# A change to a kernel

A Trainium2 kernel in raw Bass. Each change is traced through the code before it is run; then its result is given, and at the end why.

## The inputs

From the reference program:

~~~python
D_MODEL = 1024
BATCH = 1
SEQ = 512
DEPTH = 2
N_MIXERS = 2
N_POOL_GROUPS = 4
POOL_GROUP = D_MODEL // N_POOL_GROUPS
POOL_WINDOWS = (2, 4, 8, 16)
N_HEADS = 16
QK_NOPE = 64
QK_ROPE = 32
V_HEAD = 64
Q_LORA = D_MODEL // 4
KV_LORA = D_MODEL // 8
ROPE_THETA = 10000.0
D_FF = 11 * D_MODEL // 4
Q_BLOCK = 128
EPS = 1e-6
N_MOD = 9
N_POOL_LAYERS = (DEPTH + 1) // 2
N_MLA_LAYERS = DEPTH // 2
ATTN_SCALE = (QK_NOPE + QK_ROPE) ** -0.5
HEAD_DIM = 64
SB_HEADS = 8
SB_WIDTH = SB_HEADS * HEAD_DIM
NSA_HEADS = 8
NSA_KV_HEADS = 2
NSA_GROUP = NSA_HEADS // NSA_KV_HEADS
NSA_WIDTH = NSA_HEADS * HEAD_DIM
NSA_KV_WIDTH = NSA_KV_HEADS * HEAD_DIM
NSA_BRANCHES = 3
CMP_LEN = 32
CMP_STRIDE = 16
CMP_HIDDEN = 256
SEL_BLOCK = 64
SEL_TOP_N = 8
WINDOW = 512
NORM_EPS = 1e-6
FORCED_BONUS = 1e4
NEG_INF = -1e30
N_IN = 4 * SB_WIDTH + NSA_WIDTH + 6 * NSA_KV_WIDTH + NSA_BRANCHES * NSA_HEADS + NSA_WIDTH + 2 * D_MODEL
_drawn_inputs = setup_inputs
def setup_inputs(seed=0):
    out = dict(first_inputs(seed))
    for name, value in second_inputs(seed + 1).items():
        if name != "x":
            out[name + "_2"] = value
    return out
def setup_inputs(seed=0):
    import zlib
    import numpy as np
    out = dict(_drawn_inputs(seed))
    spreads = {}
    factors = {'pool_b': 3.956,
     'mla_q_norm': 6.183,
     'norm_g_2': 8.0,
     'q_norm_g_2': 8.0,
     'k_norm_g_2': 8.0,
     'cmp_pe_2': 8.0,
     'cmp_b1_2': 8.0}
    for name, (base, spread) in spreads.items():
        noise = np.random.default_rng([zlib.crc32(name.encode()), seed]).standard_normal(out[name].shape)
        drawn = base * np.exp(spread * noise) if base else spread * noise
        out[name] = __import__('jax').numpy.asarray(drawn.astype(out[name].dtype))
    for name, factor in factors.items():
        out[name] = (out[name] * factor).astype(out[name].dtype)
    return out
~~~

## The kernel

This version passes the check below. Parts that the changes do not touch are left out, as marked.

~~~python
from contextlib import ExitStack
import numpy as np
import concourse.bass as bass
from concourse import mybir
ALU = mybir.AluOpType
ACT = mybir.ActivationFunctionType
AXX = mybir.AxisListType.X
F32 = mybir.dt.float32
F32R = mybir.dt.float32r
I32 = mybir.dt.int32
P = 128
D = 1024
S = 512
NC = D // P
# ... lines 15 to 17 left out
RAW, RING, LEAD = 2, 4, 2
# ... lines 19 to 30 left out
        self.sem, self.values, self.planned, self.given = sem, {}, 0, 0
    def plan(self, *labels):
        for label in labels:
            assert label not in self.values, label
            self.planned += 1
            self.values[label] = self.planned
# ... lines 37 to 39 left out
    def at(self, label):
        return self.values[label]
    def give(self, instruction, label):
        self.given += 1
        assert self.values[label] == self.given, (label, self.values[label], self.given)
        instruction.then_inc(self.sem, 1)
# ... lines 46 to 50 left out
        self.tile, self.sem, self.count, self.free = tile, sem, 0, None
    def plan(self):
        self.count += 16
        return self.count
class Chain:
    def __init__(self, engine, sem):
        self.engine, self.sem, self.n = engine, sem, 0
# ... lines 58 to 62 left out
    def step(self, instruction):
        self.link(instruction)
        self.sync()
class Columns:
    def __init__(self):
        self.at, self.n = {}, 0
    def add(self, name, n):
        self.at[name] = self.n
# ... lines 71 to 81 left out
def kernel_program(nc, stream, ada, xT, params, consts, constsr, pool_band, mla_rope, rope_cst,
                   pos, w2, held, out, NU):
    col = param_columns()
    with ExitStack() as ctx:
        top = [(nc.sbuf_base + 63) // 64 * 64]
        def at(name, shape, dt=F32):
            size = 4 * int(np.prod(shape[1:]))
            made = nc.alloc_sbuf_tensor_at(name, shape, dt, offset=top[0])
            top[0] += (size + 31) // 32 * 32
            return made
# ... lines 92 to 103 left out
        rstd = at("rstd", [P, S])
        ta_base = top[0]
        ta = at("ta", [P, 2, S])
        tb = at("tb", [P, 2, S])
        par = at("par", [P, col.n])
        mod_base = top[0]
        mod = at("mod", [P, 18, NC])
        acol = at("acol", [P, NC])
# ... lines 112 to 116 left out
        stat = at("stat", [P, 6, 4])
# ... lines 118 to 120 left out
        h_hi = at("h_hi", [P, NC, S], F32R)
        h_lo = at("h_lo", [P, NC, S], F32R)
# ... lines 123 to 178 left out
        psum = ctx.enter_context(nc.psum_tensor("psum", [P, 8, S], F32))
# ... lines 180 to 190 left out
        hi_ready, lo_ready, lo_begun = sem("hi_ready"), sem("lo_ready"), sem("lo_begun")
# ... lines 192 to 200 left out
        sums = Signal(sem("sums"))
# ... lines 202 to 204 left out
        roots = Signal(sem("roots"))
# ... lines 206 to 209 left out
        x_ready = Signal(sem("x_ready"))
        scaled = Signal(sem("scaled"))
        part_hi = Signal(sem("part_hi"))
        h_ready = Signal(sem("h_ready"))
# ... lines 214 to 224 left out
        own = {}
        def bank(g):
            return psum[:, g % 4]
# ... lines 228 to 231 left out
        def plan_loads(first, end):
            for u in range(first, end):
# ... lines 234 to 236 left out
                slot.free = (lo_ready, u + 1)
                cur.r += 1
                cur.d += 1
        def plan_pair_load(L, j, name, slot, d, u, free):
# ... lines 241 to 243 left out
            if u is not None:
# ... lines 245 to 252 left out
        FULL = ("ffn0", ("hy", 1))
        FFNS = ("ffn0", "ffn1", "ffn2", "ffn3")
        def plan_pre(L):
            if L in FULL:
                for c in range(NC):
                    sq_ready.plan((L, "pre", c))
                    sums.plan((L, "pre", c))
                for signal in (roots, inverses, spread):
                    signal.plan((L, "pre"))
            for c in range(NC):
                scaled.plan((L, c))
                part_hi.plan((L, c))
                h_ready.plan((L, c))
        def plan_post(L):
            F = (L, "post")
            sq_ready.plan_loop(F, 2 * NC)
# ... lines 269 to 275 stand in the diff
                    signal.plan((F, which))
            for c in range(NC):
                x_ready.plan((L, c))
        def plan_ffn(L):
            u, g = own[L, "u"], own[L, "g"] = cur.u, cur.g
# ... lines 281 to 296 left out
            for j in range(PAIRS):
# ... lines 298 to 309 left out
                plan_pair_load(L, j, "a21", z, d + 2, None, (lo_ready, u + 5))
                plan_pair_load(L, j, "a22", b, d + 3, None, (lo_ready, u + 6))
                plan_pair_load(L, j, "last", w, d + 3, u + 6, (lo_ready, u + 7))
# ... lines 313 to 330 left out
        def plan_pool(L):
            own[L, "u"], own[L, "g"] = cur.u, cur.g
            plan_pre(L)
            part_hi.plan((L, "band"))
            h_ready.plan((L, "band"))
            scaled.plan((L, "columns"))
# ... lines 337 to 351 left out
        def split_hi(act, u):
            if u >= own["units"]:
                return
            tile, ready, count = source[u]
            act.wait_ge(ready, count)
            if u >= RING:
# ... lines 358 to 368 stand in the diff
                op = dve.scalar_tensor_tensor(out=w_lo[:, u % RING], in0=source[u][0], scalar=-1.0, in1=low,
                                              op0=ALU.mult, op1=ALU.subtract)
            else:
                op = dve.tensor_tensor(w_lo[:, u % RING], source[u][0], low, ALU.subtract)
            op.then_inc(lo_ready, 1)
        def low_gpsimd(pool, u):
            pool.wait_ge(hi_ready, u + 1)
            pool.tensor_tensor(w_lo[:, u % RING], source[u][0], w_hi[:, u % RING].bitcast(F32),
                               ALU.subtract).then_inc(lo_ready, 1)
        def lows_gpsimd(pool, first, end):
            pool.wait_ge(lo_ready, first)
            for u in range(first, end):
                low_gpsimd(pool, u)
        def fetch(sp, u):
            slot, free, d = home[u]
            if free is not None:
                sp.wait_ge(*free)
            sp.dma_start(slot.tile, stream[d]).then_inc(slot.sem, 16)
        def three_passes(pe, dst, weights, moving, first=True, last=True, skip=False):
# ... lines 388 to 394 left out
        def unit_blocks(u, blocks, width=P):
            s = u % RING
            return [(w_hi[:, s, b * width:(b + 1) * width], w_lo[:, s, b * width:(b + 1) * width])
                    for b in blocks]
        def chunks_of(hi, lo, ks):
            return [(hi[:, k], lo[:, k]) for k in ks]
# ... lines 401 to 407 stand in the diff
                    c = k if m < 3 else k - lag
                    if not 0 <= c < NC:
                        continue
                    if c == 0:
                        pe.wait_ge(lo_ready, u + m + 1)
                        free_bank(pe, g + m)
                    mm = three_passes(pe, bank(g + m), unit_blocks(u + m, [c]), chunks_of(h_hi, h_lo, [c]),
# ... lines 415 to 417 left out
        def dense(pe, u, g):
            pe.wait_ge(lo_ready, u + 1)
            free_bank(pe, g)
            mm = three_passes(pe, bank(g), unit_blocks(u, range(NC)), chunks_of(h_hi, h_lo, range(NC)))
# ... lines 422 to 430 left out
        def column_sums(pe, squares, b, place, first=False):
            for t in range(4):
                at_ = (4 * place + t) * WIDE
                mm = pe.matmul(psum[:, b, at_:at_ + WIDE], squares[:, t * P:(t + 1) * P], ones[:, 0:WIDE],
                               start=(first and t == 0), stop=True, skip_group_check=True)
            return mm
        def sum_columns(b, place):
            return psum[:, b, 4 * place * WIDE:4 * (place + 1) * WIDE:WIDE]
        def keep_busy(pe, b, count):
            for _ in range(count):
                pe.matmul(psum[:, b, 0:P], ident[:], ones[:], start=True, stop=True, skip_group_check=True)
        def spread_pe(pe, label, row, b):
            pe.wait_ge(inverses.sem, inverses.at(label))
            for t in range(4):
                mm = pe.matmul(psum[:, b, t * P:(t + 1) * P], stat[:, row, t:t + 1].broadcast_to((P, P)),
                               ident[:], start=(t == 0), stop=(t == 3), skip_group_check=True)
            spread.give(mm, label)
        def full_act(act, L, sources):
            for c, (src, wait) in enumerate(sources):
                if wait:
                    act.wait_ge(*wait)
                if c >= 2:
                    act.wait_ge(sums.sem, sums.at((L, "pre", c - 2)))
                sq_ready.give(act.activation(sq[:, c % 2], src, ACT.Square, scale=1.0 / 32), (L, "pre", c))
            act.wait_ge(sums.sem, sums.at((L, "pre", NC - 1)))
            roots.give(act.activation(stat[:, 3], sum_columns(4, 0), ACT.Sqrt, bias=eps[:, 0:1]), (L, "pre"))
        def full_pe(pe, L):
            for c in range(NC):
                pe.wait_ge(sq_ready.sem, sq_ready.at((L, "pre", c)))
                sums.give(column_sums(pe, sq[:, c % 2], 4, 0, first=(c == 0)), (L, "pre", c))
        def full_dve(dve, L):
            dve.wait_ge(roots.sem, roots.at((L, "pre")))
            inverses.give(dve.reciprocal(stat[:, 5], stat[:, 3]), (L, "pre"))
            if L == "ffn0":
                means_of_x(dve)
        def means_of_x(dve):
            dve.tensor_copy(stat[:, 0], sum_columns(4, 0))
        def pre_act(act, L, shift=None, between=None):
            for c in range(NC):
                act.wait_ge(scaled.sem, scaled.at((L, c)))
                if shift is None:
                    op = act.activation(h_hi[:, c], tb[:, c % 2], ACT.Copy)
                else:
                    op = act.activation(h_hi[:, c], tb[:, c % 2], ACT.Identity, bias=mod[:, shift, c:c + 1])
# ... lines 475 to 480 left out
        def scale_dve(dve, L, c, columns):
            if c >= 2:
                dve.wait_ge(h_ready.sem, h_ready.at((L, c - 2)))
# ... lines 484 to 487 left out
        def low_dve(dve, L, c, shift):
            dve.wait_ge(part_hi.sem, part_hi.at((L, c)))
            if shift is None:
                op = dve.tensor_tensor(h_lo[:, c], tb[:, c % 2], h_hi[:, c].bitcast(F32), ALU.subtract)
            else:
                op = dve.scalar_tensor_tensor(out=h_lo[:, c], in0=tb[:, c % 2], scalar=mod[:, shift, c:c + 1],
                                              in1=h_hi[:, c].bitcast(F32), op0=ALU.add, op1=ALU.subtract)
            h_ready.give(op, (L, c))
        def column_dve(dve, own_order, to, gains, index, weight=1.0):
            dve.wait_ge(mod_ready, index + 1)
            own_order.step(dve.scalar_tensor_tensor(out=to[:], in0=mod[:, index], scalar=1.0, in1=gains,
                                                    op0=ALU.add, op1=ALU.mult))
            if weight != 1.0:
                own_order.step(dve.tensor_scalar(to[:], to[:], weight, None, ALU.mult))
        def pre_dve(dve, L, columns, shift=None):
            dve.wait_ge(spread.sem, spread.at((L, "pre")))
            scale_dve(dve, L, 0, columns)
            for c in range(NC):
                if c + 1 < NC:
                    scale_dve(dve, L, c + 1, columns)
                low_dve(dve, L, c, shift)
        def post_chunk_act(act, L, n, g, y, scale=1.0 / 32, bias=0.0):
# ... lines 510 to 519 left out
            to_y, to_z = ((std[:], tb[:, 0]) if n == 0 else (ta[:, 0], ta[:, 1]) if n == NC - 1
# ... lines 521 to 525 left out
        def post_chunk_dve(dve, own_order, L, n, g, y):
# ... lines 527 to 529 left out
            if L == "pool":
                b = col.at["pool_b"] + n
                op = dve.tensor_scalar(y(n), bank(g + n), par[:, b:b + 1], pool_col[:, 0, n:n + 1],
# ... lines 533 to 539 left out
            product = dve.scalar_tensor_tensor(out=rstd[:] if n == 0 else tb[:, 1], in0=X[:, n], scalar=2.0 / D,
# ... lines 541 to 543 left out
            else:
                own_order.step(product)
                added = dve.tensor_tensor(rstd[:], rstd[:], tb[:, 1], ALU.add)
                if L != "pool" and n < NC - 1:
                    own_order.link(added)
                    dve.wait_ge(sq_ready.sem, sq_ready.at(F) + 2 * n + 2)
                    own_order.link(dve.tensor_tensor(std[:], std[:], sq[:, 0], ALU.add))
                    added = dve.tensor_tensor(tb[:, 0], tb[:, 0], sq[:, 1], ALU.add)
# ... lines 552 to 554 left out
        def post_pe(pe, L):
            F = (L, "post")
            squares, chunks = sq_ready.at(F), gathered.at(F)
            last_y, last_z = ta[:, 0], ta[:, 1]
            pe.wait_ge(gathered.sem, chunks + NC - 1)
# ... lines 560 to 581 stand in the diff
                tile = (sq, sq_odd)[n % 2]
                if n > 1:
                    pool.wait_ge(squares_added.sem, squares_added.at((F, n - 1)))
                pool.wait_ge(sq_ready.sem, sq_ready.at(F) + 2 * n + 1)
                pool.tensor_tensor(std[:], std[:], tile[:, 0], ALU.add)
                pool.wait_ge(sq_ready.sem, sq_ready.at(F) + 2 * n + 2)
                squares_added.give(pool.tensor_tensor(tb[:, 0], tb[:, 0], tile[:, 1], ALU.add), (F, n))
        def post_act(act, L, ahead):
# ... lines 590 to 610 stand in the diff
            dve.wait_ge(roots.sem, roots.at((F, "s")))
            inverses.give(dve.reciprocal(stat[:, 5], stat[:, 3]), (F, "s"))
            dve.wait_ge(spread.sem, spread.at((F, "r")))
            moved = {}
            def move(c):
                own_order.link(dve.tensor_tensor(ta[:, c % 2], y(c), psum[:, 6], ALU.mult))
# ... lines 617 to 625 stand in the diff
                if c == 0:
                    dve.wait_ge(spread.sem, spread.at((F, "s")))
                else:
# ... lines 629 to 636 stand in the diff
                return psum[:, 7, n * WIDE:n * WIDE + w]
            pe.wait_ge(value.sem, value.at("silu_c"))
            pe.wait_ge(first_loaded[0], 16)
            for k in range(BY_PE):
# ... lines 641 to 649 left out
        def first_rows_dve(dve):
# ... lines 651 to 660 left out
            def shift(k):
# ... lines 662 to 670 left out
            for k in range(NC):
                if k >= BY_PE:
                    shift(k)
# ... lines 674 to 677 left out
        def shift_dve(dve):
            b = col.at["ada_b"]
            dve.wait_ge(ada_sum, 1)
            dve.tensor_tensor(mod[:, 0], psum[:, 7, 0:NC * WIDE:WIDE], par[:, b:b + NC], ALU.add).then_inc(mod_ready, 1)
# ... lines 682 to 700 left out
        def ada_close_dve(dve, j):
            b = col.at["ada_b"]
            dve.wait_ge(ada_sum, j + 1)
            dve.tensor_tensor(mod[:, j], psum[:, 6, 0:NC], par[:, b + NC * j:b + NC * (j + 1)],
                              ALU.add).then_inc(mod_ready, 1)
        def gains(layer, sub):
            g = col.at["norm_g"] + 48 * layer + 16 * sub
            return lambda k: par[:, g + 8 * k:g + 8 * k + 8]
        POST = {"ffn0": (gains(0, 0), 2, 0.5, "pool"), "pool": (gains(0, 1), 5, 1.0, "ffn1"),
                "ffn1": (gains(0, 2), 8, 0.5, "ffn2"), "ffn2": (gains(1, 0), 11, 0.5, "mla"),
                "mla": (gains(1, 1), 14, 1.0, "ffn3"), "ffn3": (gains(1, 2), 17, 0.5, ("hy", 0))}
        PRE = {"pool": (gains(0, 1), 3), "ffn1": (gains(0, 2), 6), "ffn2": (gains(1, 0), 9),
               "mla": (gains(1, 1), 12), "ffn3": (gains(1, 2), 15)}
        def ahead(L):
            after = POST[L][3]
            return None if after == "pool" else own[after, "u"] + LEAD
        def post_columns(dve, own_order, L):
            own_gains, gate, weight, after = POST[L]
            column_dve(dve, own_order, bcol, own_gains(1), gate, weight)
            if L not in FFNS:
                next_columns(dve, own_order, L)
        def next_columns(dve, own_order, L):
            after = POST[L][3]
            if after in PRE:
                next_gains, shift = PRE[after]
                column_dve(dve, own_order, acol, next_gains(0), shift + 1)
# ... lines 727 to 736 stand in the diff
                     "ffn1": (0, 1, 1, 1, 1, 1, 1, 1, 1, 1, 2, 1, 1, 1, 1, 1, 1, 2, 1, 1, 1, 0, 0, 0)}
        DOWN_ROWS["ffn2"] = DOWN_ROWS["ffn1"]
        PAIR_CLOSES = {"ffn0": (3, 7), "ffn1": (4, 8), "ffn2": (4, 8), "ffn3": ()}
        DOWN_CLOSES_PE = {"ffn0": (6, 12, 17, 22), "ffn1": (8, 15, 22), "ffn2": (8, 15, 22), "ffn3": ()}
        DOWN_CLOSES_DVE = {"ffn0": (8, 14, 19, 23), "ffn1": (10, 17, 23), "ffn2": (10, 17, 23), "ffn3": ()}
# ... lines 742 to 761 left out
        def moving_h(odd, second):
            return list(zip(halves_of(h_hi, odd, second), halves_of(h_lo, odd, second)))
        def moving_t(x):
            return [(t_hi[:, x, k], t_lo[:, x, k]) for k in range(4)]
        def kept(name):
            return {"p1": std[:], "p5": rstd[:], "u2": sq[:, 0], "u3": sq[:, 1]}[name]
        def two(tile):
            return tile.rearrange("p (a n) -> p a n", a=2)
        def pair_pe(pe, L, j):
            u = own[L, j]
            of_a, of_b, of_c = pair_banks(j)
            def product(r, b, moving, first):
                pe.wait_ge(lo_ready, u + r + 1)
                for half in range(2):
                    mm = three_passes(pe, psum[:, b, HALF * half:HALF * half + HALF],
                                      unit_blocks(u + r, range(4 * half, 4 * half + 4)), moving,
# ... lines 778 to 808 left out
        def ffn_pe(pe, L):
            u0, g0 = own[L, "u"], own[L, "g"]
# ... lines 811 to 823 left out
            for k in range(24):
                n, m = divmod(k, 3)
                ks = range(8 * m, min(8 * m + 8, NF))
                pe.wait_ge(lo_ready, u1 + k + 1)
# ... lines 828 to 896 left out
        def ffn_act(act, L, shift):
            u0, g0 = own[L, "u"], own[L, "g"]
# ... lines 899 to 945 left out
        def up_sum_dve(dve, L, j):
            dve.wait_ge(snap.sem, snap.at((L, j, "u3")))
            joined.give(dve.tensor_tensor(sq[:, 1], sq[:, 1], rstd[:], ALU.add), (L, j, "v2"))
# ... lines 949 to 955 left out
        def pair_dve(dve, L, j):
            u, final = own[L, j], j == PAIRS - 1
            split_lo(dve, u + 3)
            if j:
                products_dve(dve, L, j - 1)
            split_lo(dve, u + 4)
# ... lines 962 to 964 left out
            split_lo(dve, u + 5)
# ... lines 966 to 970 left out
            split_lo(dve, u + 6)
# ... lines 972 to 975 left out
            split_lo(dve, u + 7)
# ... lines 977 to 979 left out
            split_lo(dve, u + 8)
# ... lines 981 to 985 left out
            split_lo(dve, u + 9)
            if final:
                a_lo_dve(dve, L, 5)
        def combine_dve(dve, L):
# ... lines 990 to 993 left out
            if L in ("ffn0", "ffn3"):
# ... lines 995 to 1009 left out
        def ffn_dve(dve, own_order, L, gains, mods):
            u0, g0 = own[L, "u"], own[L, "g"]
            if L == "ffn0":
                column_dve(dve, own_order, acol, gains(0), mods + 1)
                pre_dve(dve, L, acol, mods)
# ... lines 1015 to 1020 stand in the diff
            combine_lo_dve(dve, L, T2)
            plain_dve(dve, L, 0)
            split_lo(dve, u0 + 6)
            combine_lo_dve(dve, L, T3)
# ... lines 1025 to 1033 left out
            post_columns(dve, own_order, L)
            for k in range(24):
                if k:
                    split_lo(dve, u1 + k + LEAD)
# ... lines 1038 to 1040 left out
                if k == 22 and L == "ffn1":
                    sum_1_dve(dve, "ffn2", 0)
                if k == 21:
                    next_columns(dve, own_order, L)
                if k % 3 == 2:
                    post_chunk_dve(dve, own_order, L, k // 3, g1, y_ffn)
            follow(dve, own_order, L, y_ffn)
# ... lines 1048 to 1050 left out
                pool.wait_ge(summed.sem, summed.at((L, j, 1)))
                pool.dma_start(xr[:, 0], stream[home[L, j, "a11"][2]], accum_op=ALU.add).then_inc(added, 16)
        def ada_piece(pool, t):
            pool.wait_ge(ada_used, t - 1 - NC)
# ... lines 1055 to 1060 stand in the diff
                    ada_piece(pool, t)
                    t += 1
            for j in range(PAIRS):
                if ADA[L] and j < PAIRS - 1:
# ... lines 1065 to 1071 left out
        def ffn_sp(sp, L):
# ... lines 1073 to 1075 left out
            if L == "ffn3":
# ... lines 1077 to 1092 left out
        def pool_pe(pe, L):
            u, g = own[L, "u"], own[L, "g"]
            for group in range(4):
                pair, half = divmod(group, 2)
                s = (u + pair) % RING
                pe.wait_ge(lo_ready, u + pair + 1)
                pe.wait_ge(h_ready.sem, h_ready.at((L, 2 * group + 1)))
                ws = [tuple(w[:, s, 512 * half + 256 * k:512 * half + 256 * k + 256] for w in (w_hi, w_lo))
                      for k in range(2)]
                for t in range(4):
                    tok = slice(t * P, (t + 1) * P)
                    if half == 0:
                        free_bank(pe, g + 4 * pair + t)
                    mm = three_passes(pe, bank(g + 4 * pair + t)[:, 256 * half:256 * half + 256],
                                      [(h_hi[:, 2 * group + k, tok], h_lo[:, 2 * group + k, tok]) for k in range(2)],
# ... lines 1108 to 1111 left out
            pe.wait_ge(h_ready.sem, h_ready.at((L, "band")))
            for c in range(NC):
                free_bank(pe, g + c)
# ... lines 1115 to 1118 left out
                for t in range(4):
# ... lines 1120 to 1122 left out
                    for z in (z_hi, z_lo):
                        mm = pe.matmul(bank(g + c)[:, q0:q1], z[:, t, feat],
                                       band_hi[:, kind, c // 2, b0:b0 + q1 - q0],
                                       start=(t == 0 and z is z_hi), stop=(t == 3 and z is z_lo),
# ... lines 1127 to 1134 left out
        def pool_act(act, L, before):
            act.wait_ge(x_ready.sem, x_ready.at((before, 0)))
# ... lines 1137 to 1148 left out
            act.wait_ge(scaled.sem, scaled.at((L, "columns")))
# ... lines 1150 to 1152 left out
        def pool_dve(dve, own_order, L):
# ... lines 1154 to 1164 left out
            scaled.give(dve.tensor_tensor(pool_col[:, 2], pool_col[:, 1], par[:, b:b + NC], ALU.mult), (L, "columns"))
            dve.wait_ge(part_hi.sem, part_hi.at((L, "band")))
# ... lines 1167 to 1238 left out
        def softmax_act(act, L, A, extra):
            last = 4 * A["tasks"]
            def hi(k):
# ... lines 1242 to 1267 left out
        def softmax_dve(dve, order, L, A, extra):
# ... lines 1269 to 1288 left out
            def lo(k):
# ... lines 1290 to 1315 left out
        def evac_split_act(act, g, hi, factor=1.0):
            act.wait_ge(prod.sem, prod.at(("g", g)))
            evac_hi.give(act.activation(hi, bank(g), ACT.Copy, scale=factor), g)
        def evac_split_dve(dve, g, hi, lo, factor=1.0):
# ... lines 1320 to 1439 left out
        def mla_free(pe, g, t):
            free_bank(pe, g)
            pe.wait_ge(evac.sem, evac.at(("g", own["mla", "events"]["v", t // 2])))
# ... lines 1443 to 1459 left out
        def mla_extra(L):
            def product(pe, kind, p):
                g, u = own[L, "events"][kind, p], own[L, "unit_of"](kind, p)
                free_bank(pe, g)
                pe.wait_ge(lo_ready, u + 1)
# ... lines 1465 to 1475 left out
            def heads(kind, p):
                hi, lo = (qt_hi, qt_lo) if kind == "q" else (kt_hi, kt_lo)
# ... lines 1478 to 1545 left out
        def rope_sp(sp, L):
            for p in range(HEADS // 2):
                sp.wait_ge(h_ready.sem, h_ready.at((L, "rot", p // 2)))
# ... lines 1549 to 1557 left out
        def mla_pe(pe, L):
# ... lines 1559 to 1571 left out
            pe.wait_ge(h_ready.sem, h_ready.at((L, "cq", 1)))
            pe.wait_ge(lo_ready, u + 1)
# ... lines 1574 to 1591 left out
            for n in range(NC):
                pe.wait_ge(lo_ready, u + n + 1)
# ... lines 1594 to 1607 left out
        def split_value_act(act, label, src, hi, factor=1.0):
            act.wait_ge(scaled.sem, scaled.at(label))
            part_hi.give(act.activation(hi, src, ACT.Copy, scale=factor), label)
        def split_value_dve(dve, label, src, hi, lo):
            dve.wait_ge(part_hi.sem, part_hi.at(label))
            h_ready.give(dve.tensor_tensor(lo, src, hi.bitcast(F32), ALU.subtract), label)
        def mla_act(act, order, L):
# ... lines 1615 to 1631 left out
            for n, b, row in (("nq", 4, 1), ("nkv", 7, 3)):
                act.wait_ge(sums.sem, sums.at((L, n)))
# ... lines 1634 to 1658 left out
        def rotate_dve(dve, order, label, src, cos, sin, swapped, dst):
            order.step(dve.tensor_tensor(dst, src, cos, ALU.mult))
            dve.wait_ge(sums.sem, sums.at(label))
            order.step(dve.tensor_tensor(std[:, :dst.shape[1]], swapped, sin, ALU.mult))
            scaled.give(dve.tensor_tensor(dst, dst, std[:, :dst.shape[1]], ALU.add), label)
        def mla_dve(dve, order, L):
# ... lines 1665 to 1686 left out
            dve.wait_ge(part_hi.sem, part_hi.at((L, "rot", "k")))
# ... lines 1688 to 1695 left out
            def by_cosine(r):
                dve.wait_ge(evac.sem, evac.at(("g", g + r)))
                dve.wait_ge(h_ready.sem, h_ready.at((L, "rot", r - 2 if r >= 2 else "k")))
                order.link(dve.tensor_tensor(tb[:, r % 2], rotary(r), mrope[:, 0], ALU.mult))
            def by_sine(r):
                dve.wait_ge(sums.sem, sums.at((L, "rot", r)))
# ... lines 1702 to 1705 left out
            for first in (0, 2):
# ... lines 1707 to 1710 left out
                if first == 2:
                    dve.wait_ge(part_hi.sem, part_hi.at((L, "zeros")))
# ... lines 1713 to 1997 left out
        def stream_ready(before, c):
            if isinstance(before, tuple):
                return evac.sem, evac.at(("g", own[before, "after"] + c))
            return x_ready.sem, x_ready.at((before, c))
        def natural_pe(pe, u, g, per_unit, width, units_of, between=None):
            for m in range(units_of):
                if m and between is not None:
                    between(m)
                pe.wait_ge(lo_ready, u + m + 1)
# ... lines 2007 to 2130 left out
        def sb_dve(dve, order, L):
            def softpluses(m):
# ... lines 2133 to 2139 left out
                t, hi, lo = sb_t[:, sb_all(m)], sp_hi[:, m // 2 % 2, sb_all(m)], sp_lo[:, m // 2 % 2, sb_all(m)]
# ... lines 2141 to 2157 left out
            def out(p, phase):
                g = own[L, "sbg", p]
                if phase == 0:
                    dve.wait_ge(prod.sem, prod.at(("g", g)))
                    if p:
                        dve.wait_ge(h_ready.sem, h_ready.at((L, "ya", p - 1)))
                    dve.wait_ge(value.sem, value.at((L, "za", p)))
                    evac.give(dve.tensor_tensor(rstd[:], bank(g), za[:, p], ALU.mult), ("g", g))
                else:
                    dve.wait_ge(part_hi.sem, part_hi.at((L, "ya", p)))
# ... lines 2168 to 2180 left out
        def nsa_attention(l):
# ... lines 2182 to 2184 left out
            def run(pe, t, i, dst):
                c, side, b = parts(t)
                if t == 2 and i == 0:
                    pe.wait_ge(h_ready.sem, h_ready.at((L, "rot", 6)))
# ... lines 2189 to 2232 left out
        def merge_pe(pe, L, k):
            for x in range(MERGE_STEP * k, MERGE_STEP * (k + 1)):
# ... lines 2235 to 2237 left out
                if n == 0:
                    pe.wait_ge(lo_ready, u + 1)
# ... lines 2240 to 2265 left out
        def merge_low_dve(dve, u, part):
            columns = slice(512 * part, 512 * part + 512)
# ... lines 2268 to 2275 left out
            else:
                op.then_inc(lo_ready, 1)
        def merge_dve(dve, L, k):
# ... lines 2279 to 2285 left out
            for f in range(len(MERGE)):
                if f == 0 or MERGE[f - 1][2] != MERGE[f][2]:
                    part = k - 1 - MERGE_FIRST[f] // MERGE_STEP
                    if part in (0, 1):
                        if f == 0 and part == 0:
                            dve.wait_ge(lo_ready, own[L, "uf"] + LEAD)
                        merge_low_dve(dve, own[L, "uf"] + MERGE[f][2] + LEAD, part)
        def nsa_extra(L):
# ... lines 2294 to 2299 left out
            def add_halves_dve(dve, x):
                g, rows = own[L, "ng", x], HALVES[x % 2]
                dve.wait_ge(evac_hi.sem, evac_hi.at(g))
                if x >= 2:
                    dve.wait_ge(h_ready.sem, h_ready.at((L, "yb", x // 2 - 1)))
# ... lines 2305 to 2312 left out
            def gated_low_dve(dve, c):
                dve.wait_ge(part_hi.sem, part_hi.at((L, "yb", c)))
# ... lines 2315 to 2358 left out
        def item_act(act, l, n):
            L, g = ("hy", l), own[("hy", l), "gb"] + B_Q + n
            act.wait_ge(prod.sem, prod.at(("g", g)))
            if n >= 2:
                act.wait_ge(sums.sem, sums.at((L, "rot", n - 2)))
# ... lines 2364 to 2377 left out
        def item_sine_dve(dve, order, L, n):
            dve.wait_ge(sums.sem, sums.at((L, "rot", n)))
# ... lines 2380 to 2382 left out
        def roots_act(act, L):
            act.wait_ge(sums.sem, sums.at((L, "rot", ITEMS - 1)))
# ... lines 2385 to 2389 left out
        def inverses_dve(dve, L):
            dve.wait_ge(std_ready.sem, std_ready.at((L, "n")))
            rstd_ready.give(dve.reciprocal(rstd[0:2 * ITEMS], std[0:2 * ITEMS]), (L, "n"))
            dve.wait_ge(part_hi.sem, part_hi.at((L, "inv")))
# ... lines 2394 to 2402 left out
        def item_scale_dve(dve, order, L, n):
            if n in (2, 3):
                dve.wait_ge(h_ready.sem, h_ready.at((L, "rot", n - 2)))
# ... lines 2406 to 2419 left out
        def item_lo_dve(dve, order, L, n):
            dve.wait_ge(part_hi.sem, part_hi.at((L, "rot", n)))
# ... lines 2422 to 2443 left out
        def key_root_act(act, L):
            act.wait_ge(sums.sem, sums.at((L, "n", 6)))
# ... lines 2446 to 2460 left out
        def key_rotate_dve(dve, order, L):
# ... lines 2462 to 2464 left out
            dve.wait_ge(sums.sem, sums.at((L, "rot", 6)))
# ... lines 2466 to 2472 left out
        def key_lo_dve(dve, order, L):
            dve.wait_ge(part_hi.sem, part_hi.at((L, "rot", 6)))
# ... lines 2475 to 2480 left out
        def hybrid_pe(pe, l):
# ... lines 2482 to 2493 left out
            if l == 0:
                pe.wait_ge(part_hi.sem, part_hi.at("crr"))
# ... lines 2496 to 2505 left out
            def hidden(kv, m):
                to = g + G_H[kv]
                if m == 0:
                    pe.wait_ge(h_ready.sem, h_ready.at((L, "f", kv)))
                    free_bank(pe, to)
                v = u + B_H[kv][m]
                pe.wait_ge(lo_ready, v + 1)
# ... lines 2513 to 2541 left out
            pe.wait_ge(h_ready.sem, h_ready.at((L, "inv")))
# ... lines 2543 to 2566 left out
            pe.wait_ge(h_ready.sem, h_ready.at((L, "rot", ITEMS - 1)))
            softmax_pe(pe, L, attention, nsa_extra(L))
            u, g = own[L, "uc"], own[L, "gc"]
            early = -g % 4
            pe.wait_ge(evac.sem, evac.at(("g", own[L, "ng", 6])))
            pe.wait_ge(lo_ready, u + early // 2 + 1)
# ... lines 2573 to 2577 left out
            pe.wait_ge(h_ready.sem, h_ready.at((L, "yb", 3)))
            pe.wait_ge(gated.sem, gated.at((L, len(MERGE) - 1)))
            for n in range(NC):
                pe.wait_ge(lo_ready, u + n // 2 + 1)
# ... lines 2582 to 2588 left out
            pe.wait_ge(lo_ready, u + 1)
            free_bank(pe, g)
            for k in range(NC):
                pe.wait_ge(h_ready.sem, h_ready.at((L, "mg", k)))
# ... lines 2593 to 2596 left out
            for n in range(1, NC):
                pe.wait_ge(lo_ready, u + n + 1)
# ... lines 2599 to 2766 left out
        def hybrid_dve(dve, order, l):
# ... lines 2768 to 2776 left out
            for c in range(8):
                split_lo(dve, u + c + LEAD)
                if c < 4:
                    rows, side = SIDES[c % 2]
                    if l == 0 and c == 2:
                        dve.wait_ge(part_hi.sem, part_hi.at("crr"))
# ... lines 2783 to 2788 left out
                hi, lo = sb_keys(c - 4)
# ... lines 2790 to 2883 left out
            dve.wait_ge(h_ready.sem, h_ready.at((L, "rot", 3)))
# ... lines 2885 to 2905 left out
            def merge_lo(n):
                dve.wait_ge(part_hi.sem, part_hi.at((L, "mg", n)))
                h_ready.give(dve.scalar_tensor_tensor(out=mg_lo(n), in0=sq[:, n % 2], scalar=0.5,
                                                      in1=mg_hi[:, n].bitcast(F32), op0=ALU.mult,
                                                      op1=ALU.subtract), (L, "mg", n))
            for n in range(NC):
                dve.wait_ge(prod.sem, prod.at(("g", g + n)))
                if n >= 2:
                    dve.wait_ge(h_ready.sem, h_ready.at((L, "mg", n - 2)))
# ... lines 2915 to 2924 left out
            for n in range(NC):
                split_lo(dve, u + n + LEAD)
# ... lines 2927 to 2931 left out
        plan_ffn("ffn1")
        plan_ffn("ffn2")
        plan_mla("mla")
        plan_ffn("ffn3")
        plan_hybrid(0)
        plan_hybrid(1)
# ... lines 2938 to 2945 stand in the diff
            sp.dma_start(par[:], params).then_inc(small_loaded, 16)
            sp.dma_start(ones[:], consts[:, ONES * P:(ONES + 1) * P]).then_inc(small_loaded, 16)
            sp.dma_start(ident[:], consts[:, IDENT * P:(IDENT + 1) * P]).then_inc(small_loaded, 16)
            for k in range(4, 8):
# ... lines 2950 to 2952 left out
            for u in range(own["pool", "u"], own["ffn1", "u"]):
                fetch(sp, u)
            ffn_sp(sp, "ffn1")
            ffn_sp(sp, "ffn2")
            for u in range(own["mla", "u"], own["ffn3", "u"]):
                if u == own["mla", "wo"] + 2:
                    rope_sp(sp, "mla")
                fetch(sp, u)
            ffn_sp(sp, "ffn3")
            for u in range(own[("hy", 0), "u"], own["units"]):
# ... lines 2963 to 2968 left out
        def _(pool):
# ... lines 2970 to 2974 left out
                pool.dma_start(ada_raw[:, k], ada[first + k]).then_inc(ada_loaded[k], 16)
            for u in range(2):
                low_gpsimd(pool, u)
            ffn_pool(pool, "ffn0")
# ... lines 2979 to 2985 stand in the diff
                merge_units = own[("hy", l), "uf"] + LEAD
                lows_gpsimd(pool, first, merge_units)
                first = merge_units + MERGE_UNITS
            lows_gpsimd(pool, first, own["units"])
        @block.tensor
        def _(pe):
# ... lines 2992 to 2994 left out
            ffn_pe(pe, "ffn1")
            ffn_pe(pe, "ffn2")
            mla_pe(pe, "mla")
            ffn_pe(pe, "ffn3")
# ... lines 2999 to 3001 left out
        def _(act):
# ... lines 3003 to 3005 left out
            value.give(act.activation(silu_c[:], par[:, 0:8], ACT.Silu), "silu_c")
# ... lines 3007 to 3009 left out
            split_hi(act, 0)
            split_hi(act, 1)
            ffn_act(act, "ffn0", 0)
            pool_act(act, "pool", "ffn0")
            ffn_act(act, "ffn1", 6)
            ffn_act(act, "ffn2", 9)
            mla_act(act, order, "mla")
            ffn_act(act, "ffn3", 15)
            hybrid_act(act, order, 0, "ffn3")
            hybrid_act(act, order, 1, ("hy", 0))
        @block.vector
        def _(dve):
# ... lines 3022 to 3030 left out
            dve.wait_ge(lo_ready, 2)
            ffn_dve(dve, order, "ffn0", gains(0, 0), 0)
            pool_dve(dve, order, "pool")
            ffn_dve(dve, order, "ffn1", gains(0, 2), 6)
            ffn_dve(dve, order, "ffn2", gains(1, 0), 9)
            mla_dve(dve, order, "mla")
            ffn_dve(dve, order, "ffn3", gains(1, 2), 15)
            hybrid_dve(dve, order, 0)
            hybrid_dve(dve, order, 1)
def mla_units(units, blocks, w_in, w_uq, w_uk, w_uv, w_o):
# ... lines 3041 to 3046 left out
    queries = units(blocks(nope))
    keys = units(w_uk.reshape(P, 8, P).transpose(1, 0, 2))
    values = w_uv.reshape(1, P, UNIT)
    return [units(latents), units(blocks(rope)), queries[:1], keys, values, queries[1:],
            units(blocks(w_o))]
def hybrid_units(units, blocks, w_in, cmp_w1, w_up_a, w_up_b, w_out):
# ... lines 3053 to 3106 left out
        first, end = np.maximum(pos - w // 2, 0), np.minimum(pos + w // 2, S)
# ... lines 3108 to 3123 left out
def kernel(x, c, ada_w, ada_b, norm_g, ffn_w_in, ffn_w_out, pool_w, pool_b, pool_scale, mla_w_in,
# ... lines 3125 to 3135 left out
    def units(b):
# ... lines 3137 to 3144 left out
        first = units(np.stack([gate, up], 1)[:2])
# ... lines 3146 to 3159 left out
    def columns(v):
# ... lines 3161 to 3186 left out
~~~

## The check

Each version is built for the chip and then run in the instruction-level simulator with its race detector on. The run must end, and the outputs must be finite and agree with the reference within bounds. A version can fail by a data race, a semaphore race, a deadlock, NaN or inf, wrong values, a read of memory that it has not written, or a refusal by the build. The simulator fills memory that was never written with NaN and refuses most reads of bytes that still belong to an earlier tile. The race detector takes semaphore waits and drains, with what follows from them, as order. Queue order serves between TensorE's matmuls and transposes, except in the row-tile case below; on another engine it does not order a compute instruction's write after an earlier compute instruction's read, whatever the distance. It also counts as data races, when nothing orders them, two engines on one PSUM bank and 32-partition quadrant, reads included; two matmuls from different row tiles of one tiling mode into one bank and quadrant; and two Pool instructions in which different Q7 cores both read or both write the same 16 partitions, the cores being counted from each operand's start partition. A wait on an engine's compute instruction covers its earlier compute instructions. Most reads of SBUF or PSUM bytes last written under another tensor's name are refused, padding included.

## Change 1, to the kernel above

~~~diff
--- before.py
+++ after.py
@@ -269,7 +269,7 @@
             gathered.plan_loop(F, NC)
             if L == "pool":
                 squares_added.plan(*[(F, n) for n in range(1, NC - 1)])
-            sums.plan((F, "y"), (F, "z"))
+            sums.plan((F, "y"), (F, "z"), (F, "xy"))
             means.plan(F)
             for which in ("r", "s"):
                 for signal in (roots, inverses, spread):
@@ -358,11 +358,9 @@
                 act.wait_ge(prod.sem, prod.at(("u", u - RING)))
             act.activation(w_hi[:, u % RING], tile, ACT.Copy,
                            scale=-1.0 if u in negated else 1.0).then_inc(hi_ready, 1)
-        def split_lo(dve, u, early=False):
-            if not early and (own["by_gpsimd"] <= u < own["ffn3", "u"] + LEAD or u >= own["by_gpsimd_2"] - LEAD):
+        def split_lo(dve, u):
+            if (own["by_gpsimd"] <= u < own["ffn3", "u"] + 2 * LEAD or u >= own["by_gpsimd_2"]):
                 return
-            if u == own["ffn3", "u"] + LEAD:
-                dve.wait_ge(lo_ready, u)
             dve.wait_ge(hi_ready, u + 1)
             low = w_hi[:, u % RING].bitcast(F32)
             if u in negated:
@@ -401,7 +399,18 @@
         def free_bank(pe, g):
             pe.wait_ge(evac.sem, evac.at(("g", g - 4)))
         def dense_first(pe, L, u, g, units, lag=4):
-            for k in range(NC + lag):
+            early = range(min(units, 3))
+            pe.wait_ge(part_hi.sem, part_hi.at((L, 0)))
+            for m in early:
+                pe.wait_ge(lo_ready, u + m + 1)
+                free_bank(pe, g + m)
+                hi, lo = unit_blocks(u + m, [0])[0]
+                pe.matmul(bank(g + m), hi, h_hi[:, 0], start=True, stop=False)
+                pe.matmul(bank(g + m), lo, h_hi[:, 0], start=False, stop=False)
+            pe.wait_ge(h_ready.sem, h_ready.at((L, 0)))
+            for m in early:
+                pe.matmul(bank(g + m), unit_blocks(u + m, [0])[0][0], h_lo[:, 0], start=False, stop=False)
+            for k in range(1, NC + lag):
                 if k < NC:
                     pe.wait_ge(h_ready.sem, h_ready.at((L, k)))
                 for m in range(units):
@@ -560,22 +569,22 @@
             if L == "pool":
                 pe.wait_ge(squares_added.sem, squares_added.at((F, NC - 2)))
             column_sums(pe, std[:], 4, 0, first=True)
-            column_sums(pe, tb[:, 0], 7, 1, first=True)
+            column_sums(pe, tb[:, 0], 7, 0, first=True)
             pe.wait_ge(sq_ready.sem, squares + 2 * NC - 1)
             sums.give(column_sums(pe, last_y, 4, 0), (F, "y"))
             pe.wait_ge(sq_ready.sem, squares + 2 * NC)
-            column_sums(pe, last_z, 7, 1)
+            sums.give(column_sums(pe, last_z, 7, 0), (F, "z"))
             pe.wait_ge(gathered.sem, chunks + NC)
-            sums.give(column_sums(pe, rstd[:], 7, 0), (F, "z"))
+            sums.give(column_sums(pe, rstd[:], 4, 1), (F, "xy"))
             spread_pe(pe, (F, "r"), 2, 6)
-            keep_busy(pe, 5, 8)
+            keep_busy(pe, 5, 2)
             spread_pe(pe, (F, "s"), 5, 5)
             after = POST[L][3]
             first = own[after, "ga"] if after in FULL or after == ("hy", 0) else own[after, "g"]
             for g in range(first, first + 4):
                 pe.wait_ge(sq_ready.sem, squares + 2 * NC)
                 free_bank(pe, g)
-            keep_busy(pe, first % 4, 20)
+            keep_busy(pe, first % 4, 20 if after == "pool" else 6)
         def add_squares_gpsimd(pool, L):
             F = (L, "post")
             for n in range(1, NC - 1):
@@ -590,21 +599,24 @@
             F = (L, "post")
             act.wait_ge(sums.sem, sums.at((F, "y")))
             roots.give(act.activation(stat[:, 1], sum_columns(4, 0), ACT.Sqrt, bias=eps[:, 0:1]), (F, "r"))
-            if ahead is not None:
+            if ahead is not None and L != "mla":
                 split_hi(act, ahead)
             act.wait_ge(means.sem, means.at(F))
             roots.give(act.activation(stat[:, 3], stat[:, 0], ACT.Sqrt, bias=eps[:, 0:1]), (F, "s"))
+            if L == "mla":
+                split_hi(act, ahead)
             if ahead is not None:
                 split_hi(act, ahead + 1)
-        def post_dve(dve, own_order, L, y, after, columns, shift, ahead):
+        def post_dve(dve, own_order, L, y, after, columns, shift):
             F = (L, "post")
             dve.wait_ge(roots.sem, roots.at((F, "r")))
             inverses.give(dve.reciprocal(stat[:, 2], stat[:, 1]), (F, "r"))
             dve.wait_ge(inverses.sem, inverses.at((F, "r")))
             dve.wait_ge(sums.sem, sums.at((F, "z")))
             t = stat[:, 4]
-            own_order.step(dve.tensor_tensor(t, stat[:, 2], sum_columns(7, 1), ALU.mult))
-            own_order.step(dve.tensor_tensor(t, t, sum_columns(7, 0), ALU.add))
+            own_order.step(dve.tensor_tensor(t, stat[:, 2], sum_columns(7, 0), ALU.mult))
+            dve.wait_ge(sums.sem, sums.at((F, "xy")))
+            own_order.step(dve.tensor_tensor(t, t, sum_columns(4, 1), ALU.add))
             own_order.step(dve.tensor_tensor(t, t, stat[:, 2], ALU.mult))
             own_order.step(dve.tensor_tensor(t, t, stat[:, 0], ALU.add))
             means.give(dve.tensor_scalar(stat[:, 0], t, 0.0, None, ALU.max), F)
@@ -617,9 +629,8 @@
                 moved[c] = own_order.n
             move(0)
             for c in range(NC):
-                if c + 1 < NC:
-                    if c >= 1:
-                        dve.wait_ge(x_ready.sem, x_ready.at((L, c - 1)))
+                if 2 <= c < NC - 1:
+                    dve.wait_ge(x_ready.sem, x_ready.at((L, c - 1)))
                     move(c + 1)
                 dve.wait_ge(own_order.sem, moved[c])
                 x_ready.give(dve.tensor_tensor(X[:, c], X[:, c], ta[:, c % 2], ALU.add), (L, c))
@@ -629,8 +640,8 @@
                     low_dve(dve, after, c - 1, shift)
                 dve.wait_ge(x_ready.sem, x_ready.at((L, c)))
                 scale_dve(dve, after, c, columns)
-                if ahead is not None and c in (1, 3):
-                    split_lo(dve, ahead + c // 2, early=True)
+                if c < 2:
+                    move(c + 1)
             low_dve(dve, after, NC - 1, shift)
         def shift_pe(pe):
             def column(n, w):
@@ -727,10 +738,10 @@
         def follow(dve, own_order, L, y):
             after = POST[L][3]
             if after in PRE:
-                post_dve(dve, own_order, L, y, after, acol, PRE[after][1], ahead(L))
+                post_dve(dve, own_order, L, y, after, acol, PRE[after][1])
             else:
                 g = col.at["norm_g_2"]
-                post_dve(dve, own_order, L, y, after, par[:, g:g + 8], None, ahead(L))
+                post_dve(dve, own_order, L, y, after, par[:, g:g + 8], None)
         ADA = {"ffn0": range(2, 8), "ffn1": range(8, 13), "ffn2": range(13, 18), "ffn3": ()}
         FIRST_ROWS = {"ffn0": 2, "ffn1": 0, "ffn2": 0}
         DOWN_ROWS = {"ffn0": (0, 1, 1, 1, 1, 1, 1, 2, 1, 1, 2, 2, 1, 2, 1, 2, 2, 1, 2, 1, 2, 0, 0, 0),
@@ -1015,6 +1026,7 @@
                 split_lo(dve, u0 + 2)
                 split_lo(dve, u0 + 3)
             combine_dve(dve, L)
+            dve.wait_ge(lo_ready, u0 + 4)
             split_lo(dve, u0 + 4)
             split_lo(dve, u0 + 5)
             sum_2_dve(dve, L, 0)
@@ -1055,6 +1067,8 @@
             pool.dma_start(ada_raw[:, t % 2], ada[t]).then_inc(ada_loaded[t % 2], 16)
         def ffn_pool(pool, L):
             add_weights(pool, L, 0)
+            if L in ("ffn1", "ffn2"):
+                lows_gpsimd(pool, own[L, "u"] + LEAD, own[L, "u"] + 2 * LEAD)
             t = ADA[L][0] * NC + 2 if ADA[L] else 18 * NC
             if ADA[L]:
                 for _ in range(FIRST_ROWS[L]):
@@ -2938,8 +2952,8 @@
         last = ("hy", 1)
         assert cur.d == NU, (cur.d, NU)
         own["units"] = cur.u
-        own["by_gpsimd"] = own["mla", "u"] + 2 * LEAD
-        own["by_gpsimd_2"] = own[("hy", 0), "u"] + 2 * LEAD
+        own["by_gpsimd"] = own["mla", "u"] + LEAD
+        own["by_gpsimd_2"] = own[("hy", 0), "u"] + LEAD
         block = ctx.enter_context(nc.Block())
         @block.sync
         def _(sp):
@@ -2979,7 +2993,7 @@
             add_squares_gpsimd(pool, "pool")
             ffn_pool(pool, "ffn1")
             ffn_pool(pool, "ffn2")
-            lows_gpsimd(pool, own["by_gpsimd"], own["ffn3", "u"] + LEAD)
+            lows_gpsimd(pool, own["by_gpsimd"], own["ffn3", "u"] + 2 * LEAD)
             ffn_pool(pool, "ffn3")
             first = own["by_gpsimd_2"]
             for l in range(2):
~~~

### Trace

1. Hunks in order.
- `plan_post`: `sums` gains label "xy".
- `split_lo`: loses `early` and the `ffn3` wait; the skip range becomes `by_gpsimd <= u < ffn3.u + 4` or `u >= by_gpsimd_2`.
- `dense_first`: chunk 0 of units m < 3 is peeled off; waits on `part_hi`, `lo_ready`, `evac`, `h_ready`; banks `(g+m)%4`.
- `post_pe`: z sums move to bank 7 place 0; the `rstd` sums move from bank 7 to bank 4 place 1; `keep_busy` counts 8→2 and 20→6 or 20.
- `post_act`: for "mla", `split_hi(ahead)` moves after root "s".
- `post_dve`: reads bank 7 place 0 after "z", bank 4 place 1 after "xy"; `move` reordered; early `split_lo` removed.
- `follow`: argument dropped.
- `ffn_dve`: `wait_ge(lo_ready, u0 + 4)`.
- `ffn_pool`: GpSimd computes lows u0+2, u0+3 for ffn1 and ffn2.
- `by_gpsimd`, `by_gpsimd_2` each drop by 2; the GpSimd range ends at `ffn3.u + 4`.

2. `sums` order. PE gives y, z, xy; the plan lists y, z, xy. The assert in `give` holds.

3. Bank 4 accesses in the post phase.
- PE: `column_sums(pe, std[:], 4, 0, first=True)`, then `sums.give(column_sums(pe, last_y, 4, 0), (F, "y"))`.
- ACT: `act.wait_ge(sums.sem, sums.at((F, "y")))`, then `act.activation(stat[:, 1], sum_columns(4, 0), ACT.Sqrt, ...)`, a read of bank 4 that gives root "r".
- PE after "y": `wait_ge(sq_ready.sem, squares + 2 * NC)`, four matmuls into bank 7, `wait_ge(gathered.sem, chunks + NC)`, then new `column_sums(pe, rstd[:], 4, 1)`, four matmuls into bank 4, columns 4·WIDE to 8·WIDE.
In the passing version every PE write after "y" went to bank 7, so bank 4 belonged to ACT alone.

4. Is ACT's read ordered before the new bank 4 writes? Each PE wait between "y" and "xy" is tested.
- `sq_ready` at squares+16 (loop of `2 * NC` = 16) is given by ACT's squares of chunk 7. PE waits for squares+15 before "y", and ACT's Sqrt waits for "y". Chunk 7's squares come from `post_chunk_act`, ahead of `post_act`, so they precede the Sqrt on ACT's queue. A wait covers earlier instructions only; it does not cover the Sqrt.
- `gathered` at chunks+8 is the last of the loop of `NC` = 8, matching DVE's `post_chunk_dve` for n = 7 (k = 23 in `ffn_dve`). That comes before `follow`, and so before `dve.wait_ge(roots.sem, roots.at((F, "r")))` in `post_dve`. It carries nothing from root "r". The give line itself is left out.
- The first PE wait that follows from root "r" is `pe.wait_ge(inverses.sem, ...)` in `spread_pe(pe, (F, "r"), 2, 6)`, which stands after the "xy" matmuls.

5. Is the reverse order given, writes before the read? ACT waits only for value "y", two increments below "xy". No order that way either.

6. Do the accesses share bank and quadrant? The matmul's stationary operand is `squares[:, t*P:(t+1)*P]`, 128 columns, so the output covers all 128 partitions of bank 4. ACT reads `psum[:, 4, 0:4*WIDE:WIDE]`, also 128 partitions. The columns are disjoint. The Trainium skill, page "PSUM — Partial Sum Buffer", states that two engines on one bank and quadrant collide even at disjoint columns, and that the guard must go by bank and quadrant. The check counts this pair as a data race. The fault is structural, and first arises in the post phase of ffn0.

7. Bank 7 after the move. PE writes z sums, gives "z"; DVE waits for "z" and reads place 0. PE's next writes go to banks 4, 6, 5. Bank 7 is now clean, which step 3 shows was bought with bank 4.

8. DVE's read of bank 4 place 1 waits on "xy" and, earlier, on root "r", so it follows both PE and ACT. Values: `start=True` on the first bank 4 matmul clears the bits of the whole bank, so place 1 overwrites without `start`. The sum is right.

9. `dense_first`. Old k = 0: m < 3 had c = 0; m ≥ 3 had c = −4, skipped. The peel covers exactly those: hi·h_hi (start), lo·h_hi, hi·h_lo. `part_hi (L,0)` guards `h_hi[:, 0]`, `h_ready (L,0)` guards `h_lo[:, 0]`. Units m ≥ 3 still meet c == 0 at k = 4 with their waits. Three groups sit in three different banks. The body of `three_passes` is left out.

10. `move` order, with `ta` slot c % 2.
- c = 0: move(0), add X0 reads slot 0, wait `x_ready (L,0)`, scale 0, move(1) into slot 1.
- c = 1: wait moved[1], add X1, wait `x_ready (L,1)`, move(2) into slot 0, whose reader X0 was waited for.
- c = 2: wait `x_ready (L,1)`, move(3) into slot 1.
- c = 6: wait `x_ready (L,5)`, move(7) into slot 1. c = 7: no move.
Every `moved[c]` exists before its use, and each overwrite follows a wait on its reader.

11. `lo_ready` ownership. ffn1, ffn2: GpSimd waits `lo_ready >= u0+2`, makes u0+2 and u0+3; DVE waits u0+4 before unit u0+4, so increments stay in order. ffn3: GpSimd's range now runs to ffn3.u+3, DVE resumes behind the same wait, which replaces the removed one. mla.u+2, +3 and hybrid u+2, +3 fall in the widened ranges. `lows_gpsimd` opens with its wait on `first`. `low_gpsimd` ignores `negated`; which units are negated is left out.

12. Cycles. `hi_ready` for the ahead units comes from `post_act`, which needs no GpSimd work after these lows in the printed lines. For ffn1 the lows follow `add_squares_gpsimd` and `add_weights(pool, L, 0)`, whose `summed` wait comes from `sum_1_dve`; for ffn2 that is issued at k = 22 of ffn1, before the post phase. For ffn1 its place is left out. The "mla" reorder only delays one `split_hi`. No cycle is visible.

13. Forecast. The unordered pair of steps 3 to 6, ACT reading bank 4 against PE writing bank 4 place 1, holds on every schedule and is reached at the end of ffn0, before the new GpSimd lows of ffn1. The `negated` and `summed` questions come later and are only possible. The check should stop on a PSUM bank data race.

Verdict before the run: it fails with a data race (chance of passing: 12 in 100).

### Result

The version failed with a data race.

~~~text
PsumBankConflict: PSUM bank conflict (core 0): Activation READ(psum) and the earlier PE WRITE(psum) both use PSUM bank 4, partitions 0-31, and nothing orders them: the earlier instruction is PE instruction #2440 and engine Activation is only synchronized with PE instructions through #2432.
Prior Instruction I-4530 :  PE Matmult out=[dt.float32@psum_set+2496:[[4096, 128], [1, 64]]] in=[dt.float32@ones_70_set:[[128, 128], [1, 64]], dt.float32@rstd_57_set+384:[[512, 128], [1, 128]]] start_tensor_calc=False stop_tensor_calc=True tile_size=(128, 128) tile_position=(0, 0)  update:S[sums]++1
Current Instruction I-21298 : ACT Activation wait:S[sums]>=9 out=[dt.float32@stat_68_set+4:[[24, 128], [1, 4]]] in=[dt.float32@psum_set+2048:[[4096, 128], [64, 4]], dt.float32@eps_65_set:[[8, 128], [1, 1]], 1, 0] func=ActivationFunctionType.Sqrt  update:S[roots]++1
~~~

## Trying a fix

Steps 3 to 6 found this. PE #2440, at `psum_set+2496` from `rstd` offset 384, is the last "xy" matmul; ACT's Sqrt reads from 2048 after `sums>=9`, label "y", synchronized through #2432. PE's bank 4 writes must wait for root "r"; other printed banks would clash anew.

~~~diff
--- before.py
+++ after.py
@@ -576,4 +576,5 @@
             sums.give(column_sums(pe, last_z, 7, 0), (F, "z"))
             pe.wait_ge(gathered.sem, chunks + NC)
+            pe.wait_ge(roots.sem, roots.at((F, "r")))
             sums.give(column_sums(pe, rstd[:], 4, 1), (F, "xy"))
             spread_pe(pe, (F, "r"), 2, 6)
~~~

The Sqrt completes before root "r" counts, so the "xy" matmuls follow its read. Root "r" needs only "y", and `spread_pe` already waits on its successor, so no cycle arises. DVE reads bank 4 after "xy" and before inverse "s", which PE awaits before leaving the phase. Counts stay unchanged. The remaining risk is a later fault that this one hid: `negated` units among the GpSimd lows, or left-out waits. Chance of passing: 82 in 100.

The patched version passed the check.

The run confirms that waiting for root "r" is enough; the patched version was not run on a chip. It cures the fault with the one missing order and gives up only the overlap of the "xy" matmuls with the Sqrt. The cause's "other printed banks would clash anew" is too strong: by the printed lines bank 5 would also serve if its `column_sums` had `first=True` and `keep_busy(pe, 5, 2)` moved to bank 4, where the wait in the first `spread_pe` orders it after the Sqrt (not run). The other hunks were not tested alone.

## Why change 1 failed

The rule is from the Trainium skill, page "PSUM — Partial Sum Buffer": two engines on one bank and quadrant collide even at disjoint columns, with an error status and possibly wrong reads. A chip would be harmed when the two overlap (not run).

Before the change the `rstd` sums went to bank 7, which kept them apart from the Sqrt's read of bank 4.

The trace in hindsight. Steps 3 to 6 decided it. One sentence of step 3 is false as written: in the passing version the PE writes after "y" went to bank 7 and then to banks 6, 5 and `first % 4`. None of them went to bank 4 before the phase ended, so the conclusion of the step holds.

Step 4 rested on a left-out line, the give of `gathered`; the message confirms that it adds no order. Step 9 rested on the left-out `three_passes`. The doubts about `negated` in step 11 and `summed` in step 12 rested on left-out lines too. The patched version keeps `dense_first`, the `move` order and the GpSimd lows unchanged and passes, so none of them fails the check.

To carry over. When a matmul's output moves to another PSUM bank, list every ScalarE and VectorE access to that bank in the quadrants that the matmul writes, and find the wait that orders each against the new write. Disjoint columns in the same bank and quadrant do not separate them.
